# A change to a kernel

A Trainium2 kernel in Tile. Each change is traced through the code before it is run; then its result is given, and at the end why.

## The inputs

From the reference program:

~~~python
D_MODEL = 1024
BATCH = 1
SEQ = 512
DEPTH = 2
DEC_BATCH = 8
DEC_SEQ = 1
PAST_LEN = 1024
PAGE_SIZE = 128
N_A = DEPTH // 2
N_B = DEPTH - N_A
MEM_TOKENS = 256
MEM_HEADS = 4
MEM_W = D_MODEL // 4
MEM_HD = MEM_W // MEM_HEADS
MIX_MAIN = D_MODEL - MEM_W
RET_HEADS = 6
RET_HD = MIX_MAIN // RET_HEADS
RET_CHUNK = 128
SWA_HEADS = 12
SWA_KV_HEADS = 4
SWA_HD = MIX_MAIN // SWA_HEADS
WINDOW = 128
D_FF = 4 * D_MODEL
EPS = 1e-6
kernel_name = 'yoco_retention_swa_sink_memory_decoder'
F32 = jnp.float32
_drawn_inputs = setup_inputs
def setup_inputs(seed: int = 0) -> dict:
    key = jax.random.key(seed)
    ks = jax.random.split(key, 24)
    nrm = lambda k, shape, s: s * jax.random.normal(k, shape, jnp.float32)
    gain = lambda k, shape: 1.0 + 0.02 * jax.random.normal(k, shape, jnp.float32)
    return {
        'x_prompt': nrm(ks[0], (BATCH, SEQ, D_MODEL), 1.0),
        'x_sample': nrm(ks[1], (DEC_BATCH, DEC_SEQ, D_MODEL), 1.0),
        'cache_mem_k': nrm(ks[2], (DEPTH, DEC_BATCH, MEM_TOKENS, MEM_HEADS, MEM_HD), 1.0),
        'cache_mem_v': nrm(ks[3], (DEPTH, DEC_BATCH, MEM_TOKENS, MEM_HEADS, MEM_HD), 1.0),
        'state_ret': nrm(ks[4], (N_A, DEC_BATCH, RET_HEADS, RET_HD, RET_HD), 0.3),
        'cache_swa_k': nrm(ks[5], (DEC_BATCH, WINDOW, SWA_KV_HEADS, SWA_HD), 1.0),
        'cache_swa_v': nrm(ks[6], (DEC_BATCH, WINDOW, SWA_KV_HEADS, SWA_HD), 1.0),
        'mem_prompt': nrm(ks[7], (BATCH, MEM_TOKENS, D_MODEL), 1.0),
        'norm_mix': gain(ks[8], (DEPTH, D_MODEL)),
        'w_in_a': nrm(ks[9], (N_A, D_MODEL, 4 * MIX_MAIN + MEM_W), D_MODEL ** -0.5),
        'w_out_a': nrm(ks[10], (N_A, MIX_MAIN + MEM_W, D_MODEL), (MIX_MAIN + MEM_W) ** -0.5),
        'w_in_b': nrm(ks[11], (N_B, D_MODEL, MIX_MAIN + MEM_W), D_MODEL ** -0.5),
        'w_out_b': nrm(ks[12], (N_B, MIX_MAIN + MEM_W, D_MODEL), (MIX_MAIN + MEM_W) ** -0.5),
        'attn_sinks': nrm(ks[13], (N_B, SWA_HEADS), 1.0),
        'norm_mem': gain(ks[14], (DEPTH, D_MODEL)),
        'w_mem_kv': nrm(ks[15], (DEPTH, D_MODEL, 2 * MEM_W), D_MODEL ** -0.5),
        'norm_kv': gain(ks[16], (D_MODEL,)),
        'w_kv': nrm(ks[17], (D_MODEL, 2 * SWA_KV_HEADS * SWA_HD), D_MODEL ** -0.5),
        'norm_mlp': gain(ks[18], (DEPTH, D_MODEL)),
        'w_up': nrm(ks[19], (DEPTH, D_MODEL, D_FF), D_MODEL ** -0.5),
        'w_down': nrm(ks[20], (DEPTH, D_FF, D_MODEL), D_FF ** -0.5),
        'norm_final': gain(ks[21], (D_MODEL,)),
    }
def setup_inputs(seed=0):
    import zlib
    import numpy as np
    out = dict(_drawn_inputs(seed))
    spreads = {}
    factors = {'attn_sinks': 2.854, 'norm_mem': 2.773, 'norm_kv': 7.772, 'norm_final': 7.513}
    for name, (base, spread) in spreads.items():
        noise = np.random.default_rng([zlib.crc32(name.encode()), seed]).standard_normal(out[name].shape)
        drawn = base * np.exp(spread * noise) if base else spread * noise
        out[name] = jnp.asarray(drawn.astype(out[name].dtype))
    for name, factor in factors.items():
        out[name] = (out[name] * factor).astype(out[name].dtype)
    return out
~~~

## The kernel

This version passes the check below. Parts that the changes do not touch are left out, as marked.

~~~python
import math
from contextlib import ExitStack, contextmanager
import numpy as np
import concourse.bacc as bacc
import concourse.bass as bass
import concourse.tile as tile
from concourse import mybir
from concourse.bass_utils import run_bass_kernel_spmd
F32 = mybir.dt.float32
F32R = mybir.dt.float32r
I32 = mybir.dt.int32
AF = mybir.ActivationFunctionType
ALU = mybir.AluOpType
AX = mybir.AxisListType
P = 128
D = 1024
KT = D // P
T = 512
NB = 8
TT = T + NB
HALF = TT // 2
MEM = 256
RH = 6
NCH = T // P
SH = 12
FFG = 8
FK = 4
EPS = 1e-6
NEG = -1e30
DK = P ** -0.5
SCALE = 64 ** -0.5
RS = -8192.0
def alibi_slopes(n):
    def pow2(m):
        start = 2.0 ** (-8.0 / m)
        return [start ** (i + 1) for i in range(m)]
    if math.log2(n).is_integer():
        s = pow2(n)
    else:
        c = 2 ** int(math.floor(math.log2(n)))
        s = pow2(c) + pow2(2 * c)[0::2][: n - c]
    return np.asarray(s, np.float32)
SLOPES = alibi_slopes(SH)
LOG_G = np.log1p(-(2.0 ** (-5.0 - np.arange(RH)))).astype(np.float32)
G1 = [float(x) for x in np.exp(LOG_G)]
GC = [float(x) for x in np.exp(np.float32(P) * LOG_G)]
def head_of(blk, half):
    return 6 * (blk // 3) + 3 * half + blk % 3
GAINS = ("mix0", "mix1", "mem0", "mem1", "kv", "mlp0", "mlp1", "final")
def constants():
    idx = np.arange(P, dtype=np.float32)
    diff = idx[None, :] - idx[:, None]
    dec = np.where(diff >= 0, np.exp(np.maximum(diff, 0)[None] * LOG_G[:, None, None]), 0.0)
    wq = np.exp((idx + 1.0)[None, :] * LOG_G[:, None])
    dist = idx[:, None] + P - np.arange(2 * P, dtype=np.float32)[None, :]
    sb = np.zeros((P, P + 1), np.float32)
    msk = np.zeros((P, 2, P), np.float32)
    for j in range(4):
        for h in range(SH):
            sb[32 * j + h] = -SLOPES[h] * (P - np.arange(P + 1, dtype=np.float32))
    for b in range(NB):
        msk[b, b // 4, 32 * (b % 4):32 * (b % 4) + 32] = 1.0
    groups = {
        "c": {"ident": np.eye(P), "ones": np.ones((P, 1))},
        "ca": {"decay": (dec * DK).transpose(1, 0, 2), "wq": np.broadcast_to(wq[None], (P, RH, P)),
               "wk": np.exp((P - 1.0 - idx)[:, None] * LOG_G[None, :]) * DK},
        "cb": {"nd": np.where((dist >= 0) & (dist <= P), -dist, NEG), "sbias": sb, "msk": msk},
    }
    return {g: {n: np.ascontiguousarray(a, np.float32).reshape(P, -1) for n, a in c.items()} for g, c in groups.items()}
CONSTS = constants()
def build(tc, d, o):
    nc = tc.nc
    with ExitStack() as ctx:
        pool = lambda name, bufs, **kw: ctx.enter_context(tc.tile_pool(name=name, bufs=bufs, **kw))
# ... lines 75 to 78 left out
        sp = pool("sp", 2)
        banks = dict(mm=3, ws=2, wt=2, ot=1)
        pp = pool("pp", 1, space=bass.MemoryType.PSUM)
        now = {}
        @contextmanager
        def phase(name, **tags):
            with tc.tile_pool(name=name, bufs=1) as w:
                now["w"], now["tags"] = w, tags
                yield
        def ps(name, role):
            return pp.tile([P, 512], F32, name=name, tag=role, bufs=banks[role])
        def half(name, dt=F32, shape=None):
            return hp.tile(shape or [P, 4, TT], dt, name=name, tag="half")
        def blk(name, shape=None, tag="blk"):
            return now["w"].tile(shape or [P, TT], F32, name=name, tag=tag, bufs=now["tags"][tag])
        def ld(name, shape):
            return blk(name, shape, "ld")
        def small(name, shape, tag=None):
            return sp.tile(shape, F32, name=name, tag=tag or name)
        f = lambda ap: ap.bitcast(F32)
        v2 = lambda ap: ap.rearrange("p (a b) -> p a b", a=2)
        class Pair:
            def __init__(self, name):
                self.name, self.t = name, {}
            def _at(self, part, kt):
                k = part, kt // 4
                if k not in self.t:
                    self.t[k] = half(f"{self.name}{part}{kt // 4}", F32R)
                return self.t[k][:, kt % 4, :]
            def hi(self, kt, sl=slice(0, TT), rows=slice(0, P)):
                return self._at("h", kt)[rows, sl]
            def lo(self, kt, sl=slice(0, TT), rows=slice(0, P)):
                return self._at("l", kt)[rows, sl]
            def put(self, kt, src, sl=slice(0, TT), rows=slice(0, P)):
                nc.scalar.copy(out=self.hi(kt, sl, rows), in_=src)
                nc.vector.tensor_sub(out=self.lo(kt, sl, rows), in0=src, in1=f(self.hi(kt, sl, rows)))
        gains = cp.tile([P, len(GAINS), KT], F32, name="gains")
        sinks = cp.tile([P, SH + 1], F32, name="sinks")
        qdm = cp.tile([P, 2, NB, 32], F32, name="qdm")
        x = [cp.tile([P, TT], F32, name=f"x{i}") for i in range(KT)]
        nc.sync.dma_start(out=gains, in_=d["gains"])
        idle = cp.tile([P, 512], mybir.dt.bfloat16, name="idle")
        nc.vector.memset(idle, 0.0)
        t = ps("idle", "ot")
        for _ in range(10):
# ... lines 124 to 127 left out
        def const(group, get):
            n = sum(a.shape[1] for a in CONSTS[group].values())
            t = get([P, n], F32, name=group)
            nc.sync.dma_start(out=t, in_=d[group])
            out, i = [], 0
            for a in CONSTS[group].values():
                out.append(t[:, i:i + a.shape[1]])
                i += a.shape[1]
            return out
        ident, ones = const("c", cp.tile)
        def gain(name, kt):
            return gains[:, GAINS.index(name), kt:kt + 1]
        def chunk(src, n, name, get=wp.tile):
            raw = wp.tile([P, n], F32, name=f"{name}r", tag="wr")
            wh = get([P, n], F32R, name=f"{name}h", tag="wh")
            wl = get([P, n], F32R, name=f"{name}l", tag="wl")
            def fill(s=slice(0, n)):
                nc.sync.dma_start(out=raw[:, s], in_=src[:, s])
                nc.scalar.copy(out=wh[:, s], in_=raw[:, s])
                nc.vector.tensor_sub(out=wl[:, s], in0=raw[:, s], in1=f(wh[:, s]))
            return (wh, wl), fill
        def weights(*args, **kw):
            w, fill = chunk(*args, **kw)
            fill()
            return w
        halves = [slice(i * HALF, i * HALF + HALF) for i in range(2)]
        def product(t, w, act, b, s, order, nb, k):
            wh, wl = w
            for kt in order:
                ws = slice((kt * nb + b) * P, (kt * nb + b + 1) * P)
                for m, (w, a) in enumerate(((wh, act.hi), (wh, act.lo), (wl, act.hi))):
                    nc.tensor.matmul(t, w[:, ws], a(kt, halves[s]), start=kt == k[0] and m == 0, stop=kt == k[-1] and m == 2)
        def project(src, act, name, order=range(KT), nb=1):
            w = weights(src, len(order) * nb * P, name)
            for b in range(nb):
                for s, ts in enumerate(halves):
                    t = ps(f"{name}{b}{s}", "mm")[:, :HALF]
                    product(t, w, act, b, s, order, nb, order)
                    yield b, ts, t
        def split(a, kt, g):
            nc.scalar.mul(out=a.hi(kt), in_=x[kt], mul=gain(g, kt))
            nc.vector.scalar_tensor_tensor(
                out=a.lo(kt), in0=x[kt], scalar=gain(g, kt), in1=f(a.hi(kt)), op0=ALU.mult, op1=ALU.subtract)
        def split_gain(name, g):
            a = Pair(name)
            for kt in range(KT):
                split(a, kt, g)
            return a
        def rsqrt(out, v):
            n = list(v.shape)
            j, u, t = (small(f"rq{i}", n) for i in "jut")
            nc.vector.tensor_scalar(out=j.bitcast(I32), in0=v.bitcast(I32), scalar1=1, scalar2=None,
                                    op0=ALU.arith_shift_right)
            nc.vector.tensor_scalar(out=u.bitcast(I32), in0=j.bitcast(I32), scalar1=-1.0, scalar2=float(0x5F3759DF),
                                    op0=ALU.mult, op1=ALU.add)
            c = 1.0
            for i in range(3):
# ... lines 185 to 190 left out
        class Rms:
            def __init__(self, n, cw, name, tag):
                self.n, self.cw, self.name, self.tag = n, cw, name, tag
                self.acc = blk(f"{name}acc", [P, n], tag)
            def add(self, kt, src, eng=None):
                sq = self.acc if kt == 0 else blk(f"{self.name}sq{kt}", [P, self.n], self.tag)
                nc.scalar.square(out=sq, in_=src)
                if kt:
                    (eng or (nc.vector if kt == KT - 1 else nc.gpsimd)).tensor_add(out=self.acc, in0=self.acc, in1=sq)
            def finish(self):
                n, cw, name = self.n, self.cw, self.name
                nch = n // cw
                t = ps(f"{name}ms", "ot")
                for i in range(nch):
                    nc.tensor.matmul(t[:cw, i:i + 1], self.acc[:, i * cw:i * cw + cw], ones[:, 0:1], start=True, stop=True)
                v, y = small(f"rv{nch}", [cw, nch]), small(f"ry{nch}", [cw, nch])
                nc.vector.tensor_scalar(out=v, in0=t[:cw, 0:nch], scalar1=1.0 / D, scalar2=EPS, op0=ALU.mult, op1=ALU.add)
                rsqrt(y, v)
                r = rp.tile([P, n], F32, name=f"{name}r", tag="rms")
                per = 512 // cw
                for i in range(0, nch, per):
                    k = min(per, nch - i)
                    t = ps(f"{name}mt{i}", "wt")
                    for m in range(k):
                        nc.tensor.transpose(t[:, m * cw:m * cw + cw], y[:, i + m:i + m + 1].to_broadcast([cw, P]),
                                            ident[:cw, :cw])
                    nc.scalar.copy(out=r[:, i * cw:(i + k) * cw], in_=t[:, :k * cw])
                return y, r
        def rms(name, tag="blk"):
            m = Rms(TT, TT // 5, name, tag)
            for kt in range(KT):
                m.add(kt, x[kt])
            return m
        def evac(out, ts, t, r, scale=1.0):
            nc.vector.scalar_tensor_tensor(out=out[:, ts], in0=t, scalar=scale / RS, in1=r[:, ts], op0=ALU.mult, op1=ALU.mult)
        def normed(m, jobs):
            r = m.finish()[1]
            for out, scale in jobs:
                nc.vector.scalar_tensor_tensor(out=out, in0=out, scalar=scale / RS, in1=r, op0=ALU.mult, op1=ALU.mult)
            return r
        def first(m, jobs):
            for src, act, name, out in jobs:
                for _, ts, t in project(src, act, name):
                    nc.scalar.copy(out=out[:, ts], in_=t)
            return normed(m, [(j[-1], 1.0) for j in jobs])
        def residual(mb, ts, t):
            nc.vector.tensor_add(out=x[mb][:, ts], in0=t, in1=x[mb][:, ts])
        memkv, memx, ca, cb = {}, {}, {}, {}
        def mem_load():
            t = half("memx", shape=[P, KT, MEM])
            nc.sync.dma_start(out=t, in_=d["memT"])
            memx["x"] = [t[:, kt, :] for kt in range(KT)]
        def mem_rms():
            m = Rms(MEM, P, "mem", "qkv")
            for kt in range(KT):
                m.add(kt, memx["x"][kt])
            rt, r = m.finish()
            memx["rt"] = cp.tile([P, 2], F32, name="mem_rt")
            memx["r"] = cp.tile([P, MEM], F32, name="mem_r")
            nc.vector.tensor_scalar(out=memx["rt"], in0=rt, scalar1=1.0 / RS, scalar2=None, op0=ALU.mult)
            nc.vector.tensor_scalar(out=memx["r"], in0=r, scalar1=1.0 / RS, scalar2=None, op0=ALU.mult)
        def mem_kv(l):
            mh = half(f"mh{l}", F32R, [P, KT, MEM])
            ml = half(f"ml{l}", F32R, [P, KT, MEM])
            for kt in range(KT):
                if kt == KT // 2:
                    yield
                g, m = gain(f"mem{l}", kt), memx["x"][kt]
                nc.scalar.mul(out=mh[:, kt, :], in_=m, mul=g)
                nc.vector.scalar_tensor_tensor(
                    out=ml[:, kt, :], in0=m, scalar=g, in1=f(mh[:, kt, :]), op0=ALU.mult, op1=ALU.subtract)
            kT = cp.tile([P, 2, MEM], F32, name=f"memk{l}")
            v = cp.tile([P, 2, MEM], F32, name=f"memv{l}")
            for mb in range(2):
                wh, wl = weights(d["w_mem_kv"][l, mb], KT * P, f"wmk{l}{mb}")
                t = ps(f"memk{l}{mb}", "mm")[:, :MEM]
                for kt in range(KT):
                    ws = slice(kt * P, kt * P + P)
                    for m, (w, a) in enumerate(((wh, mh), (wh, ml), (wl, mh))):
                        nc.tensor.matmul(t, w[:, ws], a[:, kt, :], start=kt == 0 and m == 0, stop=kt == KT - 1 and m == 2)
                nc.vector.tensor_mul(out=kT[:, mb, :], in0=t, in1=memx["r"])
                yield
            for i in range(2):
                wh, wl = weights(d["w_mem_kv"][l, 2 + i], KT * P, f"wmv{l}{i}")
                t = ps(f"memv{l}{i}", "mm")[:, :2 * P].rearrange("p (s e) -> p s e", s=2)
                for s in range(2):
                    ms = slice(s * P, s * P + P)
                    for kt in range(KT):
                        ws = slice(kt * P, kt * P + P)
                        for m, (a, w) in enumerate(((mh, wh), (ml, wh), (mh, wl))):
                            nc.tensor.matmul(t[:, s, :], a[:, kt, ms], w[:, ws],
                                             start=kt == 0 and m == 0, stop=kt == KT - 1 and m == 2)
                for s in range(2):
                    nc.scalar.mul(out=v[:, s, i * P:i * P + P], in_=t[:, s, :], mul=memx["rt"][:, s:s + 1])
                yield
            nc.gpsimd.dma_start(out=o["mem_k"][l], in_=kT)
            nc.gpsimd.dma_start(out=o["mem_v"][l], in_=v)
            memkv[l] = (kT, v)
        def mem_attention(l, qm, out):
            kT, v = memkv[l]
            for bl in range(2):
                for hh in range(2):
                    r = slice(64 * hh, 64 * hh + 64)
                    p = [blk(f"p{l}{bl}{hh}{qp}", [P, 2, MEM], "wp") for qp in range(2)]
                    for qp in range(2):
                        s = ps(f"ms{l}{bl}{hh}{qp}", "ws").rearrange("p (b m) -> p b m", b=2)
                        for b in range(2):
                            q0 = (2 * qp + b) * P
                            nc.tensor.matmul(s[:, b, :], qm[bl][r, q0:q0 + P], kT[r, bl, :], start=True, stop=True)
                        nm, sm, ri = (small(n, [P, 2]) for n in ("nm", "sm", "ri"))
                        nc.vector.tensor_reduce(out=nm, in_=s, axis=AX.X, op=ALU.max, negate=True)
                        for b in range(2):
                            nc.scalar.activation(out=p[qp][:, b, :], in_=s[:, b, :], func=AF.Exp,
                                                 bias=nm[:, b:b + 1], accum_out=sm[:, b:b + 1])
                        nc.vector.reciprocal(out=ri, in_=sm)
                        for b in range(2):
                            pb = p[qp][:, b, :]
                            nc.vector.tensor_scalar(out=pb, in0=pb, scalar1=ri[:, b:b + 1], scalar2=None, op0=ALU.mult)
                    pv = ps(f"mo{l}{bl}{hh}", "ot")
                    for mh in range(2):
                        t = ps(f"mt{l}{bl}{hh}{mh}", "wt")
                        for qb in range(NCH):
                            nc.tensor.transpose(t[:, qb * P:qb * P + P], p[qb // 2][:, qb % 2, mh * P:mh * P + P], ident)
                        pT = blk(f"mpT{l}{bl}{hh}{mh}", [P, T], "wpT")
                        (nc.scalar.copy if mh else nc.vector.tensor_copy)(out=pT, in_=t)
                        nc.tensor.matmul(pv[r, :], v[:, mh, (2 * bl + hh) * 64:(2 * bl + hh) * 64 + 64], pT,
                                         start=mh == 0, stop=mh == 1)
                    out.put(6 + bl, pv[r, :], slice(0, T), r)
                    yield
        def mem_sample(l, qm, out):
            for bl in range(2):
                for hh in range(2):
                    r = slice(64 * hh, 64 * hh + 64)
                    nc.vector.tensor_copy(out=qdm[r, bl, :, 2 * bl + hh], in_=qm[bl][r, T:TT])
            for g in range(2):
                s = ps(f"ss{l}{g}", "ws")[:, 0:MEM]
                for j in range(4):
                    kc = ld(f"kc{l}{g}{j}", [P, 2, MEM])
                    nc.sync.dma_start(out=kc, in_=d["mem_k"][l, :, 4 * g + j])
                    for bl in range(2):
                        nc.tensor.matmul(s[32 * j:32 * j + 32, :], qdm[:, bl, 4 * g + j, :], kc[:, bl, :],
                                         start=bl == 0, stop=bl == 1, tile_position=(0, 32 * j))
                p = blk(f"sp{l}{g}", [P, MEM], "wp")
                nm, sm, ri = (small(n, [P, 1]) for n in ("snm", "ssm", "sri"))
                nc.vector.tensor_reduce(out=nm, in_=s, axis=AX.X, op=ALU.max, negate=True)
                nc.scalar.activation(out=p, in_=s, func=AF.Exp, bias=nm, accum_out=sm)
                nc.vector.reciprocal(out=ri, in_=sm)
                nc.vector.tensor_scalar(out=p, in0=p, scalar1=ri, scalar2=None, op0=ALU.mult)
                t = ps(f"st{l}{g}", "wt")[:, 0:MEM]
                for mh in range(2):
                    nc.tensor.transpose(t[:, mh * P:mh * P + P], p[:, mh * P:mh * P + P], ident)
                pT = blk(f"spT{l}{g}", [P, 2, P], "wpT")
                nc.vector.tensor_copy(out=pT.rearrange("p a b -> p (a b)"), in_=t)
                ov = ps(f"sv{l}{g}", "ot")[:, 0:MEM]
                for j in range(4):
                    vc = ld(f"vc{l}{g}{j}", [P, 2, MEM])
                    nc.sync.dma_start(out=vc, in_=d["mem_v"][l, :, 4 * g + j])
                    for mh in range(2):
                        nc.tensor.matmul(ov[32 * j:32 * j + 32, :], pT[:, mh, 32 * j:32 * j + 32], vc[:, mh, :],
                                         start=mh == 0, stop=mh == 1, tile_position=(0, 32 * j))
                osb = blk(f"so{l}{g}", [P, MEM], "wp")
                nc.scalar.copy(out=osb, in_=ov)
                tv = ps(f"sx{l}{g}", "wt")[:, 0:MEM].rearrange("p (l j c) -> p l j c", l=2, j=4)
                for bl in range(2):
                    nc.tensor.transpose(tv[:, bl], osb[:, bl * P:bl * P + P], ident)
                res = small("mres", [P, 2, 4])
                for bl in range(2):
                    for hh in range(2):
                        r = slice(64 * hh, 64 * hh + 64)
                        nc.vector.tensor_copy(out=res[r, bl, :], in_=tv[r, bl, :, 2 * bl + hh])
                for bl in range(2):
                    out.put(6 + bl, res[:, bl, :], slice(T + 4 * g, T + 4 * g + 4))
                yield
        def retention(h, q, k, v, out):
# ... lines 365 to 367 left out
                t = ps(f"rt{h}{i}", "wt")
# ... lines 369 to 378 left out
            t = ps(f"rs{h}", "ws")
# ... lines 380 to 385 left out
            t = ps(f"rk{h}", "ws")
            for n in range(NCH):
                nc.tensor.matmul(t[:, n * P:n * P + P], ktok[:, n, :], vtok[:, n, :], start=True, stop=True)
            S = blk(f"S{h}", [P, NCH, P], "wpT")
# ... lines 390 to 398 left out
                t = ps(f"rb{h}{g}", "wt").rearrange("p (b e) -> p b e", e=P)
# ... lines 400 to 409 left out
            NG = NCH + 2
# ... lines 411 to 433 left out
            tx, ty = ps(f"rx{h}", "wt"), ps(f"ry{h}", "wt")
# ... lines 435 to 437 left out
            nc.vector.tensor_copy(out=out[:, T:TT].rearrange("p (g j) -> p g j", g=2),
                                  in_=ty[:, 0:2 * P].rearrange("p (g j c) -> p g j c", g=2, j=4)[:, :, :, 0])
        def win_pair(kb, q, kT, vt, out, role):
            for qb in range(NCH):
                qs = slice(qb * P, qb * P + P)
                k0 = 0 if qb else P
                nk = 2 * P - k0
                ks = slice((qb - 1) * P + k0, qb * P + P)
                ot = ps(f"wo{kb}{qb}", "ot")
                for hh in range(2):
                    r = slice(64 * hh, 64 * hh + 64)
                    g = 2 * kb + hh
                    s = [ps(f"ws{g}{qb}{i}", role if i else "ws").rearrange("p (b m) -> p b m", b=2) for i in range(2)]
                    sv = [s[i // 2][:, i % 2, k0:] for i in range(3)]
                    for i in range(3):
                        nc.tensor.matmul(sv[i], q[3 * kb + i][r, qs], kT[r, ks], start=True, stop=True)
                    p = blk(f"wp{g}{qb}", [P, 3, 2 * P], "wp")
                    pv = p[:, :, k0:]
                    hq = 6 * kb + 3 * hh
                    for i in range(3):
                        nc.vector.scalar_tensor_tensor(out=pv[:, i, :], in0=cb["nd"][:, k0:], scalar=float(SLOPES[hq + i]),
                                                       in1=sv[i], op0=ALU.mult, op1=ALU.add)
                    m, nm, sm, es = (small(f"w{i}", [P, 3]) for i in ("m", "nm", "sm", "es"))
                    sk = sinks[:, hq:hq + 3]
                    nc.vector.tensor_reduce(out=m, in_=pv, axis=AX.X, op=ALU.max)
                    nc.vector.tensor_max(out=m, in0=m, in1=sk)
                    nc.vector.tensor_scalar(out=nm, in0=m, scalar1=-1.0, scalar2=None, op0=ALU.mult)
                    nc.vector.tensor_sub(out=es, in0=sk, in1=m)
                    nc.scalar.activation(out=es, in_=es, func=AF.Exp)
                    for i in range(3):
                        nc.scalar.activation(out=pv[:, i, :], in_=pv[:, i, :], func=AF.Exp, bias=nm[:, i:i + 1],
                                             accum_out=sm[:, i:i + 1])
                    nc.vector.tensor_add(out=sm, in0=sm, in1=es)
                    nc.vector.reciprocal(out=sm, in_=sm)
                    for i in range(3):
                        nc.gpsimd.tensor_scalar(out=pv[:, i, :], in0=pv[:, i, :], scalar1=sm[:, i:i + 1], scalar2=None,
                                                op0=ALU.mult)
                    kbs = range(k0 // P, 2)
                    for kk in kbs:
                        t = ps(f"wt{g}{qb}{kk}", "wt")
                        for i in range(3):
                            nc.tensor.transpose(t[:, i * P:i * P + P], p[:, i, kk * P:kk * P + P], ident)
                        pT = blk(f"wpT{g}{qb}{kk}", [P, 3 * P], "wpT")
                        nc.scalar.copy(out=pT, in_=t[:, 0:3 * P])
                        nc.tensor.matmul(ot[r, 0:3 * P], vt[:, qb - 1 + kk, g * 64:g * 64 + 64],
                                         pT, start=kk == k0 // P, stop=kk == 1)
                for i in range(3):
                    out.put(3 * kb + i, ot[:, i * P:i * P + P], qs)
                yield
        def win_sample(q, kT, vs, out):
            for i in range(6):
                for hh in range(2):
# ... lines 490 to 497 left out
            for g in range(2):
                s = ps(f"wss{g}", "ws")[:, 0:P + 1]
# ... lines 500 to 522 left out
                t = ps(f"wst{g}", "wt")
# ... lines 524 to 539 left out
                osb = blk(f"wsosb{g}", [P, MEM], "wp")
                nc.scalar.copy(out=osb, in_=ov)
                tv = ps(f"wsx{g}", "wt")[:, 0:MEM].rearrange("p (l j c) -> p l j c", l=2, j=4)
                for kb in range(2):
                    nc.tensor.transpose(tv[:, kb], osb[:, kb * P:kb * P + P], ident)
                res = small("wres", [P, 6, 4])
                for i in range(6):
                    for hh in range(2):
                        r = slice(64 * hh, 64 * hh + 64)
                        nc.vector.tensor_copy(out=res[r, i, :], in_=tv[r, i // 3, :, head_of(i, hh)])
                for i in range(6):
                    out.put(i, res[:, i, :], slice(T + 4 * g, T + 4 * g + 4))
                yield
        def mlp(l, last):
            a = split_gain(f"f{l}", f"mlp{l}")
            m = rms(f"f{l}")
            r = {}
            side = iter(()) if last else mem_kv(1)
            def up(g):
                hid = Pair(f"hid{l}{g}")
                us = [blk(f"u{l}{g}{mb}s", tag="u") for mb in range(FK)]
                src = lambda mb: (d["w_up"][l, g * FK + mb], a, f"u{l}{g}{mb}")
                if not r:
                    r[0] = first(m, [(*src(mb), us[mb]) for mb in range(2)])
                for mb, u in enumerate(us):
                    if g or mb > 1:
                        for _, ts, t in project(*src(mb)):
                            evac(u, ts, t, r[0])
                    nc.vector.scalar_tensor_tensor(out=u, in0=u, scalar=0.0, in1=u, op0=ALU.max, op1=ALU.mult)
                    hid.put(mb, u)
                if g:
                    next(side, None)
                return hid
            def down(g, hid):
                for n in range(KT // 2):
                    for b, ts, t in project(d["w_down"][l, g, n], hid, f"d{l}{g}{n}", range(FK), 2):
                        residual(2 * n + b, ts, t)
            def down_last(g, hid):
                ws = [weights(d["w_down"][l, g, n], FK * 2 * P, f"d{l}{g}{n}", get=wp.tile if n < 3 else now["w"].tile)
                      for n in range(KT // 2)]
                norm = iter(())
                for s, ts in enumerate(halves):
                    m = Rms(HALF, HALF // 4, f"y{s}", f"y{s}")
                    for mb in range(KT):
                        t = ps(f"d{l}{g}{mb}{s}", "mm")[:, :HALF]
                        product(t, ws[mb // 2], hid, mb % 2, s, range(FK), 2, range(FK))
                        residual(mb, ts, t)
                        m.add(mb, x[mb][:, ts])
                        next(norm, None)
                    steps(norm, 99)
                    norm = final(m, s, ts)
                steps(norm, 99)
            prev = up(0)
            for g in range(1, FFG):
                cur = up(g)
                down(g - 1, prev)
                prev = cur
            (down_last if last else down)(FFG - 1, prev)
        def steps(work, n=1):
            for _ in range(n):
                next(work, None)
        def layer_a():
            orq = [half(f"orq{i}") for i in range(2)]
            oret = [orq[h // 4][:, h % 4, :] for h in range(RH)]
            qm = [orq[1][:, 2 + i, :] for i in range(2)]
            out = Pair("oa")
            def beside():
                yield from mem_kv(0)
                yield from mem_sample(0, qm, out)
                yield from mem_attention(0, qm, out)
            side = beside()
            a = Pair("a")
            nc.gpsimd.memset(qdm, 0.0)
            chunks = [chunk(d["w_in_a"][i], D, f"qm{i}") for i in range(2)]
            acc = {(i, s): ps(f"qm{i}{s}", "ws" if i and s else "mm")[:, :HALF] for i in range(2) for s in range(2)}
            for kt in range(KT):
                if kt % 2 == 0:
                    for _, fill in chunks:
                        fill(slice(kt * P, kt * P + 2 * P))
                nc.sync.dma_start(out=x[kt], in_=d["xT"][:, kt, :])
                split(a, kt, "mix0")
                for (i, s), t in acc.items():
                    product(t, chunks[i][0], a, 0, s, [kt], 1, range(KT))
            m = Rms(TT, TT // 5, "a", "qkv")
            for kt in range(KT):
                m.add(kt, x[kt], nc.vector)
            for (i, s), t in acc.items():
                nc.scalar.copy(out=qm[i][:, halves[s]], in_=t)
            r = normed(m, [(q, SCALE) for q in qm])
            decay, wq, ca["wk"] = const("ca", now["w"].tile)
            ca["decay"] = decay.rearrange("p (h q) -> p h q", h=RH)
            ca["wq"] = wq.rearrange("p (h q) -> p h q", h=RH)
            nc.sync.dma_start(out=sinks, in_=d["sinks"])
            for h in range(RH):
                qkv = [blk(f"{s}{h}", tag="qkv") for s in "qkv"]
                for i in range(3):
                    for _, ts, t in project(d["w_in_a"][2 + 3 * h + i], a, f"qkv{h}{i}"):
                        evac(qkv[i], ts, t, r)
                    if h:
                        steps(side)
                retention(h, *qkv, oret[h])
                if h == 0:
                    mem_load()
                    mem_rms()
            steps(side, 99)
            for h in range(RH):
                gt = blk(f"gt{h}")
                for _, ts, t in project(d["w_in_a"][20 + h], a, f"ga{h}"):
                    evac(gt, ts, t, r, 0.5)
                th = blk(f"th{h}")
                nc.scalar.activation(out=th, in_=gt, func=AF.Tanh)
                nc.vector.scalar_tensor_tensor(out=gt, in0=th, scalar=1.0, in1=gt, op0=ALU.add, op1=ALU.mult)
                nc.vector.tensor_mul(out=gt, in0=gt, in1=oret[h])
                out.put(h, gt)
            for mb in range(KT):
                for _, ts, t in project(d["w_out_a"][mb], out, f"oa{mb}", [6, 7, 0, 1, 2, 3, 4, 5]):
                    residual(mb, ts, t)
        def layer_b():
            kvx = split_gain("kv", "kv")
            b = split_gain("b", "mix1")
            m = rms("b", "wp")
            r = None
            sb = now["w"].tile
            cb["qdw"] = sb([P, 2, NB, 32], F32, name="qdw")
            nc.gpsimd.memset(cb["qdw"], 0.0)
            cb["nd"], cb["sbias"], msk = const("cb", sb)
            cb["msk"] = msk.rearrange("p (g q) -> p g q", g=2)
            qb_ = [half(f"qb{i}") for i in range(2)]
            q = [qb_[i // 4][:, i % 4, :] for i in range(8)]
            qm = q[6:8]
            kvb = half("kvb", shape=[P, 4 * TT])
            kT = [kvb[:, i * TT:(i + 1) * TT] for i in range(2)]
            vt = kvb[:, 2 * TT:2 * TT + NCH * MEM].rearrange("p (n e) -> p n e", n=NCH)
            vT = [blk(f"vT{i}") for i in range(2)]
            src = lambda i: (d["w_kv"][i], kvx, f"kv{i}")
            r = first(m, [(*src(i), kT[i]) for i in range(2)])
            for i in range(2):
                for _, ts, t in project(*src(2 + i)):
                    evac(vT[i], ts, t, r)
            nc.gpsimd.dma_start(out=o["swa_kp"], in_=kvb[:, 0:2 * TT].rearrange("p (i t) -> p i t", i=2)[:, :, T - P:T])
            for n in range(2):
                t = ps(f"vtokp{n}", "wt")
                for m in range(2):
                    for i in range(2):
                        nc.tensor.transpose(t[:, m * MEM + i * P:m * MEM + i * P + P],
                                            vT[i][:, (2 * n + m) * P:(2 * n + m + 1) * P], ident)
                nc.scalar.copy(out=vt[:, 2 * n:2 * n + 2, :].rearrange("p b e -> p (b e)"), in_=t)
            nc.gpsimd.dma_start(out=o["swa_vp"], in_=vt[:, NCH - 1, :])
            vs = small("vs", [P, 2, NB])
            for i in range(2):
                nc.vector.tensor_copy(out=vs[:, i, :], in_=vT[i][:, T:TT])
            out = Pair("ob")
            def project_q(blocks):
                for i in blocks:
                    for _, ts, t in project(d["w_in_b"][i], b, f"qb{i}"):
                        evac(q[i], ts, t, r, SCALE)
            project_q(range(3))
            w0 = win_pair(0, q, kT[0], vt, out, "ws")
            w1 = win_pair(1, q, kT[1], vt, out, "mm")
            ms, ws, ma = mem_sample(1, qm, out), win_sample(q, kT, vs, out), mem_attention(1, qm, out)
            steps(w0, 2)
            project_q(range(6, 8))
            steps(w0, 2)
            project_q(range(3, 6))
            for w in (ms, w1, ma, ws, w1, ma, ms, w1, ma, ws, w1, ma):
                steps(w)
            for mb in range(KT):
                for _, ts, t in project(d["w_out_b"][mb], out, f"ob{mb}"):
                    residual(mb, ts, t)
        def final(m, s, ts):
            r = m.finish()[1]
            y = now["w"].tile([P, KT, HALF], F32, name=f"y{s}", tag="y", bufs=1)
            for kt in range(KT):
                nc.vector.scalar_tensor_tensor(out=y[:, kt], in0=x[kt][:, ts], scalar=gains[:, len(GAINS) - 1, kt:kt + 1], in1=r, op0=ALU.mult, op1=ALU.mult)
                if kt % 4 == 3:
                    nc.sync.dma_start(out=o["yT"][:, kt - 3:kt + 1, ts], in_=y[:, kt - 3:kt + 1])
                yield
        with phase("A", blk=2, qkv=6, wp=2, wpT=2, qw=1, kvs=1, ld=5):
            layer_a()
        with phase("FA", blk=4, u=4):
# ... lines 720 to 724 left out
OUTS = {
    "yT": (P, KT, TT), "ret_p": (P, RH, P), "ret_s": (P, RH, NB, P), "swa_kp": (P, 2, P), "swa_vp": (P, MEM),
    "swa_ks": (P, 2, NB, P), "swa_vs": (P, NB, MEM), "mem_k": (2, P, 2, MEM), "mem_v": (2, P, 2, MEM),
}
def _fm(a):
    return a.T.reshape(-1, P, a.shape[0]).transpose(1, 0, 2)
def _tiles(w, n=P):
    k, m = w.shape
    return w.reshape(k // P, P, m // n, n).transpose(2, 1, 0, 3).reshape(m // n, P, -1)
def kernel(**inputs):
    i = {k: np.asarray(v) for k, v in inputs.items()}
    heads = [head_of(b, s) for b in range(6) for s in range(2)]
    cols = np.concatenate([np.arange(64 * h, 64 * h + 64) for h in heads] + [np.arange(768, 1024)])
    blocks_a = [24, 25] + [j * 6 + h for h in range(RH) for j in range(3)] + list(range(18, 24))
    g = {"mix0": i["norm_mix"][0], "mix1": i["norm_mix"][1], "mem0": i["norm_mem"][0], "mem1": i["norm_mem"][1],
         "kv": i["norm_kv"], "mlp0": i["norm_mlp"][0], "mlp1": i["norm_mlp"][1], "final": i["norm_final"]}
    sinks = np.zeros((P, SH + 1), np.float32)
    sinks[:, :SH] = i["attn_sinks"][0][None]
    for j in range(4):
        sinks[32 * j:32 * j + SH, SH] = i["attn_sinks"][0]
    arrays = {
        **{n: np.concatenate(list(c.values()), axis=1) for n, c in CONSTS.items()},
        "gains": np.stack([g[n].reshape(KT, P) for n in GAINS]).transpose(2, 0, 1),
        "sinks": sinks,
        "xT": np.concatenate([_fm(i["x_prompt"][0]), _fm(i["x_sample"][:, 0])], axis=2),
        "memT": _fm(i["mem_prompt"][0]),
        "w_in_a": _tiles(i["w_in_a"][0])[blocks_a],
        "w_out_a": _tiles(i["w_out_a"][0]),
        "w_in_b": _tiles(i["w_in_b"][0][:, cols]),
        "w_out_b": _tiles(i["w_out_b"][0][cols]),
        "w_kv": _tiles(i["w_kv"]),
        "w_mem_kv": np.stack([_tiles(w) for w in i["w_mem_kv"]]),
        "w_up": np.stack([_tiles(w) for w in i["w_up"]]),
        "w_down": np.stack([np.stack([_tiles(h, 2 * P) for h in np.split(w, FFG)]) for w in i["w_down"]]),
        "mem_k": i["cache_mem_k"].reshape(2, NB, MEM, 2, P).transpose(0, 4, 1, 3, 2),
        "mem_v": i["cache_mem_v"].reshape(2, NB, 2, P, MEM).transpose(0, 3, 1, 2, 4),
        "S0": i["state_ret"][0].transpose(2, 1, 0, 3),
        "swa_k": i["cache_swa_k"].reshape(NB, P, 2, P).transpose(3, 2, 0, 1),
        "swa_v": i["cache_swa_v"].reshape(NB, P, MEM).transpose(1, 0, 2),
    }
    nc = bacc.Bacc("TRN2", target_bir_lowering=False, num_devices=1)
    feed, d, o = {}, {}, {}
    for n, a in arrays.items():
        feed[f"in_{n}"] = np.ascontiguousarray(a)
        d[n] = nc.dram_tensor(f"in_{n}", a.shape, F32, kind="ExternalInput").ap()
    for n, s in OUTS.items():
        o[n] = nc.dram_tensor(f"out_{n}", s, F32, kind="ExternalOutput").ap()
# ... lines 772 to 774 left out
    z = {n: np.asarray(res[f"out_{n}"]) for n in OUTS}
    y = z["yT"].transpose(2, 1, 0).reshape(TT, D)
    return (
        np.ascontiguousarray(y[:T]).reshape(1, T, D),
        np.ascontiguousarray(y[T:]).reshape(NB, 1, D),
        np.ascontiguousarray(z["ret_p"].transpose(1, 0, 2))[None, None],
        np.ascontiguousarray(z["ret_s"].transpose(2, 1, 0, 3))[None],
        np.ascontiguousarray(z["swa_kp"].transpose(2, 1, 0)).reshape(1, P, 4, 64),
        np.ascontiguousarray(z["swa_vp"]).reshape(1, P, 4, 64),
        np.ascontiguousarray(z["swa_ks"].transpose(2, 3, 1, 0)).reshape(NB, P, 4, 64),
        np.ascontiguousarray(z["swa_vs"].transpose(1, 0, 2)).reshape(NB, P, 4, 64),
        np.ascontiguousarray(z["mem_k"].transpose(0, 3, 2, 1)).reshape(2, 1, MEM, 4, 64),
        np.ascontiguousarray(z["mem_v"].transpose(0, 2, 1, 3)).reshape(2, 1, MEM, 4, 64),
    )
~~~

## The check

Each version is built for the chip and then run in the instruction-level simulator with its race detector on. The run must end, and the outputs must be finite and agree with the reference within bounds. A version can fail by a data race, a semaphore race, a deadlock, NaN or inf, wrong values, a read of memory that it has not written, or a refusal by the build. The simulator fills memory that was never written with NaN and refuses most reads of bytes that still belong to an earlier tile. Tile gives a tile its slot at its first write; tiles of one tag take their slots in the order in which the code first writes them, while other ready work may be reordered; a deadlock over slots is found when the kernel is built. The race detector takes semaphore waits and drains, with what follows from them, as order. Queue order serves between TensorE's matmuls and transposes, except in the row-tile case below; on another engine it does not order a compute instruction's write after an earlier compute instruction's read, whatever the distance. It also counts as data races, when nothing orders them, two engines on one PSUM bank and 32-partition quadrant, reads included; two matmuls from different row tiles of one tiling mode into one bank and quadrant; and two Pool instructions in which different Q7 cores both read or both write the same 16 partitions, the cores being counted from each operand's start partition. A wait on an engine's compute instruction covers its earlier compute instructions. Most reads of SBUF or PSUM bytes last written under another tensor's name are refused, padding included.

## Change 1, to the kernel above

~~~diff
--- before.py
+++ after.py
@@ -30,6 +30,8 @@
 DK = P ** -0.5
 SCALE = 64 ** -0.5
 RS = -8192.0
+ORDER_A = "hmhhmhkhkhkhkhshshahahahahhhgggggg"
+ORDER_B = "ksakakakasqqqwwqwqwqSSWWWW"
 def alibi_slopes(n):
     def pow2(m):
         start = 2.0 ** (-8.0 / m)
@@ -228,11 +230,11 @@
             for out, scale in jobs:
                 nc.vector.scalar_tensor_tensor(out=out, in0=out, scalar=scale / RS, in1=r, op0=ALU.mult, op1=ALU.mult)
             return r
-        def first(m, jobs):
+        def first(m, jobs, scale=1.0):
             for src, act, name, out in jobs:
                 for _, ts, t in project(src, act, name):
                     nc.scalar.copy(out=out[:, ts], in_=t)
-            return normed(m, [(j[-1], 1.0) for j in jobs])
+            return normed(m, [(j[-1], scale) for j in jobs])
         def residual(mb, ts, t):
             nc.vector.tensor_add(out=x[mb][:, ts], in0=t, in1=x[mb][:, ts])
         memkv, memx, ca, cb = {}, {}, {}, {}
@@ -270,22 +272,21 @@
                         nc.tensor.matmul(t, w[:, ws], a[:, kt, :], start=kt == 0 and m == 0, stop=kt == KT - 1 and m == 2)
                 nc.vector.tensor_mul(out=kT[:, mb, :], in0=t, in1=memx["r"])
                 yield
+            t = [ps(f"memv{l}{s}", "mm")[:, :MEM] for s in range(2)]
             for i in range(2):
                 wh, wl = weights(d["w_mem_kv"][l, 2 + i], KT * P, f"wmv{l}{i}")
-                t = ps(f"memv{l}{i}", "mm")[:, :2 * P].rearrange("p (s e) -> p s e", s=2)
                 for s in range(2):
                     ms = slice(s * P, s * P + P)
-                    for kt in range(KT):
-                        ws = slice(kt * P, kt * P + P)
+                    for n in range(KT // 2):
+                        kt, ws = KT // 2 * i + n, slice(n * MEM, n * MEM + MEM)
                         for m, (a, w) in enumerate(((mh, wh), (ml, wh), (mh, wl))):
-                            nc.tensor.matmul(t[:, s, :], a[:, kt, ms], w[:, ws],
-                                             start=kt == 0 and m == 0, stop=kt == KT - 1 and m == 2)
-                for s in range(2):
-                    nc.scalar.mul(out=v[:, s, i * P:i * P + P], in_=t[:, s, :], mul=memx["rt"][:, s:s + 1])
-                yield
+                            nc.tensor.matmul(t[s], a[:, kt, ms], w[:, ws], start=kt == 0 and m == 0, stop=kt == KT - 1 and m == 2)
+            for s in range(2):
+                nc.scalar.mul(out=v[:, s, :], in_=t[s], mul=memx["rt"][:, s:s + 1])
             nc.gpsimd.dma_start(out=o["mem_k"][l], in_=kT)
             nc.gpsimd.dma_start(out=o["mem_v"][l], in_=v)
             memkv[l] = (kT, v)
+            yield
         def mem_attention(l, qm, out):
             kT, v = memkv[l]
             for bl in range(2):
@@ -586,28 +587,26 @@
                         residual(mb, ts, t)
                         m.add(mb, x[mb][:, ts])
                         next(norm, None)
-                    steps(norm, 99)
                     norm = final(m, s, ts)
-                steps(norm, 99)
+                for _ in norm:
+                    pass
             prev = up(0)
             for g in range(1, FFG):
                 cur = up(g)
                 down(g - 1, prev)
                 prev = cur
             (down_last if last else down)(FFG - 1, prev)
-        def steps(work, n=1):
-            for _ in range(n):
-                next(work, None)
+        def run(order, **work):
+            for w in order:
+                next(work[w], None)
+            for w in work.values():
+                for _ in w:
+                    pass
         def layer_a():
             orq = [half(f"orq{i}") for i in range(2)]
             oret = [orq[h // 4][:, h % 4, :] for h in range(RH)]
             qm = [orq[1][:, 2 + i, :] for i in range(2)]
             out = Pair("oa")
-            def beside():
-                yield from mem_kv(0)
-                yield from mem_sample(0, qm, out)
-                yield from mem_attention(0, qm, out)
-            side = beside()
             a = Pair("a")
             nc.gpsimd.memset(qdm, 0.0)
             chunks = [chunk(d["w_in_a"][i], D, f"qm{i}") for i in range(2)]
@@ -622,7 +621,7 @@
                     product(t, chunks[i][0], a, 0, s, [kt], 1, range(KT))
             m = Rms(TT, TT // 5, "a", "qkv")
             for kt in range(KT):
-                m.add(kt, x[kt], nc.vector)
+                m.add(kt, x[kt])
             for (i, s), t in acc.items():
                 nc.scalar.copy(out=qm[i][:, halves[s]], in_=t)
             r = normed(m, [(q, SCALE) for q in qm])
@@ -630,19 +629,17 @@
             ca["decay"] = decay.rearrange("p (h q) -> p h q", h=RH)
             ca["wq"] = wq.rearrange("p (h q) -> p h q", h=RH)
             nc.sync.dma_start(out=sinks, in_=d["sinks"])
-            for h in range(RH):
-                qkv = [blk(f"{s}{h}", tag="qkv") for s in "qkv"]
-                for i in range(3):
-                    for _, ts, t in project(d["w_in_a"][2 + 3 * h + i], a, f"qkv{h}{i}"):
-                        evac(qkv[i], ts, t, r)
-                    if h:
-                        steps(side)
-                retention(h, *qkv, oret[h])
-                if h == 0:
-                    mem_load()
-                    mem_rms()
-            steps(side, 99)
-            for h in range(RH):
+            def heads():
+                for h in range(RH):
+                    qkv = [blk(f"{s}{h}", tag="qkv") for s in "qkv"]
+                    for i in range(3):
+                        for _, ts, t in project(d["w_in_a"][2 + 3 * h + i], a, f"qkv{h}{i}"):
+                            evac(qkv[i], ts, t, r)
+                        if i < 2:
+                            yield
+                    retention(h, *qkv, oret[h])
+                    yield
+            def gate(h):
                 gt = blk(f"gt{h}")
                 for _, ts, t in project(d["w_in_a"][20 + h], a, f"ga{h}"):
                     evac(gt, ts, t, r, 0.5)
@@ -651,6 +648,13 @@
                 nc.vector.scalar_tensor_tensor(out=gt, in0=th, scalar=1.0, in1=gt, op0=ALU.add, op1=ALU.mult)
                 nc.vector.tensor_mul(out=gt, in0=gt, in1=oret[h])
                 out.put(h, gt)
+            def memory():
+                mem_load()
+                yield
+                mem_rms()
+                yield
+            run(ORDER_A, h=heads(), g=(gate(h) for h in range(RH)), m=memory(), k=mem_kv(0),
+                s=mem_sample(0, qm, out), a=mem_attention(0, qm, out))
             for mb in range(KT):
                 for _, ts, t in project(d["w_out_a"][mb], out, f"oa{mb}", [6, 7, 0, 1, 2, 3, 4, 5]):
                     residual(mb, ts, t)
@@ -671,38 +675,32 @@
             kT = [kvb[:, i * TT:(i + 1) * TT] for i in range(2)]
             vt = kvb[:, 2 * TT:2 * TT + NCH * MEM].rearrange("p (n e) -> p n e", n=NCH)
             vT = [blk(f"vT{i}") for i in range(2)]
-            src = lambda i: (d["w_kv"][i], kvx, f"kv{i}")
-            r = first(m, [(*src(i), kT[i]) for i in range(2)])
-            for i in range(2):
-                for _, ts, t in project(*src(2 + i)):
-                    evac(vT[i], ts, t, r)
-            nc.gpsimd.dma_start(out=o["swa_kp"], in_=kvb[:, 0:2 * TT].rearrange("p (i t) -> p i t", i=2)[:, :, T - P:T])
-            for n in range(2):
-                t = ps(f"vtokp{n}", "wt")
-                for m in range(2):
+            vs = small("vs", [P, 2, NB])
+            out = Pair("ob")
+            def project_kv(i):
+                for _, ts, t in project(d["w_kv"][i], kvx, f"kv{i}"):
+                    evac((kT + vT)[i], ts, t, r)
+                if i == 1:
+                    nc.gpsimd.dma_start(out=o["swa_kp"],
+                                        in_=kvb[:, 0:2 * TT].rearrange("p (i t) -> p i t", i=2)[:, :, T - P:T])
+                if i == 3:
+                    for n in range(2):
+                        t = ps(f"vtokp{n}", "wt")
+                        for m in range(2):
+                            for i in range(2):
+                                nc.tensor.transpose(t[:, m * MEM + i * P:m * MEM + i * P + P],
+                                                    vT[i][:, (2 * n + m) * P:(2 * n + m + 1) * P], ident)
+                        nc.scalar.copy(out=vt[:, 2 * n:2 * n + 2, :].rearrange("p b e -> p (b e)"), in_=t)
+                    nc.gpsimd.dma_start(out=o["swa_vp"], in_=vt[:, NCH - 1, :])
                     for i in range(2):
-                        nc.tensor.transpose(t[:, m * MEM + i * P:m * MEM + i * P + P],
-                                            vT[i][:, (2 * n + m) * P:(2 * n + m + 1) * P], ident)
-                nc.scalar.copy(out=vt[:, 2 * n:2 * n + 2, :].rearrange("p b e -> p (b e)"), in_=t)
-            nc.gpsimd.dma_start(out=o["swa_vp"], in_=vt[:, NCH - 1, :])
-            vs = small("vs", [P, 2, NB])
-            for i in range(2):
-                nc.vector.tensor_copy(out=vs[:, i, :], in_=vT[i][:, T:TT])
-            out = Pair("ob")
-            def project_q(blocks):
-                for i in blocks:
-                    for _, ts, t in project(d["w_in_b"][i], b, f"qb{i}"):
-                        evac(q[i], ts, t, r, SCALE)
-            project_q(range(3))
-            w0 = win_pair(0, q, kT[0], vt, out, "ws")
-            w1 = win_pair(1, q, kT[1], vt, out, "mm")
-            ms, ws, ma = mem_sample(1, qm, out), win_sample(q, kT, vs, out), mem_attention(1, qm, out)
-            steps(w0, 2)
-            project_q(range(6, 8))
-            steps(w0, 2)
-            project_q(range(3, 6))
-            for w in (ms, w1, ma, ws, w1, ma, ms, w1, ma, ws, w1, ma):
-                steps(w)
+                        nc.vector.tensor_copy(out=vs[:, i, :], in_=vT[i][:, T:TT])
+            def project_q(i):
+                for _, ts, t in project(d["w_in_b"][i], b, f"qb{i}"):
+                    evac(q[i], ts, t, r, SCALE)
+            r = first(m, [(d["w_in_b"][6 + i], b, f"qb{6 + i}", qm[i]) for i in range(2)], SCALE)
+            run(ORDER_B, k=(project_kv(i) for i in range(4)), q=(project_q(i) for i in range(6)),
+                w=win_pair(0, q, kT[0], vt, out, "ws"), W=win_pair(1, q, kT[1], vt, out, "ws"),
+                s=mem_sample(1, qm, out), S=win_sample(q, kT, vs, out), a=mem_attention(1, qm, out))
             for mb in range(KT):
                 for _, ts, t in project(d["w_out_b"][mb], out, f"ob{mb}"):
                     residual(mb, ts, t)
@@ -753,7 +751,8 @@
         "w_in_b": _tiles(i["w_in_b"][0][:, cols]),
         "w_out_b": _tiles(i["w_out_b"][0][cols]),
         "w_kv": _tiles(i["w_kv"]),
-        "w_mem_kv": np.stack([_tiles(w) for w in i["w_mem_kv"]]),
+        "w_mem_kv": np.stack([np.concatenate([_tiles(w[:, :MEM]), *(_tiles(h, MEM) for h in np.split(w[:, MEM:], 2))])
+                              for w in i["w_mem_kv"]]),
         "w_up": np.stack([_tiles(w) for w in i["w_up"]]),
         "w_down": np.stack([np.stack([_tiles(h, 2 * P) for h in np.split(w, FFG)]) for w in i["w_down"]]),
         "mem_k": i["cache_mem_k"].reshape(2, NB, MEM, 2, P).transpose(0, 4, 1, 3, 2),
~~~

### Trace

1. Hunks in order.
- `ORDER_A`, `ORDER_B`: host strings that fix emission order.
- `first`: gains a `scale`, passed on to `normed`.
- `mem_kv`: the V part now holds two "mm" banks `t[0]`, `t[1]` across two weight chunks. `v` is scaled once per `s`, and one final yield replaces two.
- `down_last`: `steps(norm, 99)` goes, and a drain loop follows the last half.
- `run` replaces `steps`.
- `layer_a`: `beside` goes. `m.add` returns to its default engines. `heads`, `gate`, `memory` are now generators or functions run by `ORDER_A`; tags "qkv", "blk", "half" are touched.
- `layer_b`: the q-memory blocks 6 and 7 go through `first`; `project_kv`, `project_q` run by `ORDER_B`; `W` takes role "ws" where it took "mm".
- Host: `w_mem_kv` V part is retiled.

2. `first(..., SCALE)`. The jobs are `qm[0]` and `qm[1]`. `nc.scalar.copy(out=out[:, ts], in_=t)` fills both halves of 260 columns, then `normed` multiplies by `scale / RS` and r. The old path used `evac(q[i], ts, t, r, SCALE)`, which has the same factor. In `mlp` the default 1.0 stays. Closed.

3. `w_mem_kv` layout. `_tiles(w[:, :MEM])` gives [2, 128, 8·128=1024]. Each `_tiles(h, MEM)` takes a [512, 256] half: k//P=4, m//n=1, giving [1, 128, 4·256=1024]. The concatenation is [4, 128, 1024], as the chunk's `KT * P` = 1024 columns requires. In the loop, i=0 covers kt 0..3 and i=1 covers kt 4..7, with `ws` from n·256. This matches rows 512i+128n. Closed.

4. Do the two V accumulations disturb each other's has_written bits? `t[0]` and `t[1]` are separate tiles, each padded to a bank. The Trainium skill's PSUM page says a first_mm clears only its own bank by quadrant. For each s, the start is at kt=0, m=0 (i=0) and the stop at kt=7, m=2 (i=1). "mm" has 3 banks, two are held, and no yield lies between, so no project asks for them meanwhile. Output width 256 fp32 fits a bank. `memx["rt"][:, s:s+1]` is token-block s, and tokens are on the output's partitions. Closed.

5. `mem_kv` step count. Yields: at kt=4, after mb=0, after mb=1, and the last one after `memkv[l] = (kT, v)`. That is 4. In `mlp(0)`, `next(side, None)` runs for g=1..7, 7 calls, so `memkv[1]` exists before layer B. In `ORDER_A`, four k precede the first s and a. Closed.

6. `final` drain. The generator yields once per kt, 8 in all. For half 0, `next(norm, None)` runs 8 times inside half 1's mb loop, so all instructions are emitted, the DMA at kt=7 included. Half 1 is drained by the for loop. "y" has bufs=1; y1 is first written after y0's stores are emitted. Closed.

7. `m.add(kt, x[kt])` in layer A: the adds for kt 1..6 go to GpSimd, with both operands in SBUF; kt=7 goes to VectorE. Legal, and the semaphores come from the framework. Closed.

8. `ORDER_B` = k s a k a k a k a s qqq ww q w q w q SS WWWW. k occurs four times, so `project_kv(3)`, which writes `vt` and `vs`, precedes the first w. w needs q[0..2], emitted by qqq. S and W follow all six q. s occurs twice and a four times, using `qm` written by `first`. `r` is a closure variable, assigned before `run`. No name is read before it is bound. The "ws" bank count is 2 and `win_pair` takes two at a time, as it already does for `w`. The phase's own tags and win_sample are partly left out and are not judged.

9. `ORDER_A` by hand: "hmhhmh" has 4 h, "khkhkhkh" 4, "shsh" 2, "ahahahah" 4, "hh" 2, then "gggggg". That is 16 h before the first g.

10. How many does `heads` need? Per head: `if i < 2: yield` gives two yields, then `retention(h, *qkv, oret[h])` and one more. Three per head, so 18 steps for six heads. Steps 1..3 are head 0, steps 13..15 are head 4, and step 16 is only head 5's projection i=0. Retention of head 5 belongs to step 18.

11. What does `run` do with the shortfall? `for w in order: next(work[w], None)` goes through the string first. Only afterwards does `for w in work.values(): for _ in w: pass` resume `heads` for steps 17 and 18. The six g steps are therefore emitted before them. Each `next` on `(gate(h) for h in range(RH))` runs one gate, so the sixth runs gate(5).

12. Gates 0..4 read oret[0..4], written by retention calls at steps 3, 6, 9, 12, 15. gate(5) executes `nc.vector.tensor_mul(out=gt, in0=gt, in1=oret[h])` with oret[5] = `orq[1][:, 1, :]`. Who has written those bytes? `orq[1][:, 0, :]` comes from head 4, and `orq[1][:, 2, :]` and `[:, 3, :]` from `qm`. Row 1 has only `retention(5)` as writer, at step 18. The framework orders by traced order: it sees a read and then a later write, and makes the write wait for the read. No reordering can put the write first.

13. Could the bytes hold something usable? `orq` tiles are the first taken from the "half" tag, so no earlier half tile has occupied the slot. The bytes are unwritten, filled with NaN. The multiply reads 520 columns of them, and `out.put(5, gt)` would spread NaN through "oa" into `x`. The parts of retention left out do not matter, since the whole call is emitted later.

14. Other ordering in layer A: `mem_load` at the first m, `mem_rms` at the second, after head 0 (step 3). `mem_rms` uses "qkv" with 6 slots while no head is open. k follows. qdm is zeroed before use. No separate fault is found.

15. Forecast: the gate of head 5 reads its retention output before anything has written it, certain on every schedule. The first sign is a read of never-written memory; NaN in the outputs would be the consequence. No race or deadlock precedes it in the printed lines.

Verdict before the run: it reads memory that it has not written, or goes out of bounds (chance of passing: 3 in 100).

### Result

The version read memory that it had not written, or went out of bounds.

~~~text
RuntimeError: Attempt to read data for sbuf tensor orq1_106 (id: 20) accessed memory that's uninitialized
~~~

## Trying a fix

Steps 10 to 12 found it: the tensor `orq1_106` in the message is `orq[1]`, whose row 1 `gate(5)` reads at the sixth `g`. `ORDER_A` must supply 18 `h` before its gates, not 16. The counts of `k`, `q` and `w` in `ORDER_B` suffice.

~~~diff
--- before.py
+++ after.py
@@ -31,5 +31,5 @@
 SCALE = 64 ** -0.5
 RS = -8192.0
-ORDER_A = "hmhhmhkhkhkhkhshshahahahahhhgggggg"
+ORDER_A = "hmhhmhkhkhkhkhshshahahahahhhhhgggggg"
 ORDER_B = "ksakakakasqqqwwqwqwqSSWWWW"
 def alibi_slopes(n):
~~~

Steps 17 and 18 of `heads` now run before the first `g`, so `retention(5)` writes `oret[5]` before `gate(5)` reads it. No tile or bank is added. The remaining risk is layer B: `ob` tiles are first written while `kvx` and `b` both live, up to 12 "half" tiles, and that pool's size is in left-out lines. The later projections need no new "half" tile, so a wait should resolve. Chance of passing: 83 in 100.

The patched version passed the check.

The run confirms that two more `h` suffice and that no second fault stood behind, the feared wait in layer B included; the patched version was not run on a chip. The patch cures the fault and keeps the generators. "18 `h` before its gates" asks too much: only the sixth `g` needs all 18, so earlier gates could still stand among the heads. "The later projections need no new "half" tile" is too wide as well: `project_q(0)` makes the first write to `qb_[0]`. It holds for the remaining `project_kv` calls, and only those must run before the tiles of `kvx` can be released.

## Why change 1 failed

The deciding rule comes from the code, where order of emission is program order, and from the message: in the simulator most reads of unwritten bytes, this one included, are refused. Tile cannot move a write traced later ahead of the read. Before the change, one loop ran all retention calls and a second loop the gates. A chip would be harmed too (not run): head 5's gate would multiply stale bytes into `out`, and retention's result would come too late.

The trace in hindsight. Steps 9 to 12 decided it, and their counts hold.

Step 13 is false in "`orq` tiles are the first taken from the "half" tag". Slots go at first write, and `split(a, kt, "mix0")` writes Pair `a`'s half tiles before the copies into `qm` write `orq[1]`. The finding survives, because row 1 still has no earlier writer under that name.

The spread of NaN in step 13 was not run, as the read was refused first. Steps 8 and 13 noted left-out parts, and the finding did not depend on them. The patched version settles the suspicions closed in steps 2 to 8 and 14 for the simulator only.

To carry over. When straight loops become generators driven by an order string, count the resumptions each needs until its writer is emitted, and compare with the characters ahead of the first reader. A drain loop after the string emits the remainder too late for readers already in it.
